# A change to a kernel

A Trainium2 kernel in raw Bass. Each change is traced through the code before it is run; then its result is given, and at the end why.

## The inputs

From the reference program:

~~~python
D_MODEL = 1024
BATCH = 1
SEQ = 512
DEPTH = 2
CTX_LEN = 256
GRID_W = 64
ROPE_BASE = 10000.0
Q_BLOCK = 128
EPS = 1e-6
NEG_INF = -1e30
MLA_HEADS = 8
MLA_Q_RANK = 384
MLA_KV_RANK = 256
MLA_NOPE = 64
MLA_ROPE = 32
MLA_V = 64
SWA_HEADS = 8
SWA_KV_HEADS = 2
SWA_HEAD_DIM = 64
WINDOW = 128
DIFF_HEADS = 8
DIFF_HALF = 64
DIFF_V = 128
N_EXPERTS = 64
N_GROUPS = 8
TOPK_GROUPS = 4
TOP_K = 8
EXPERT_FF = 256
SHARED_FF = 256
ROUTED_SCALE = 2.5
MOE_BLOCK = 128
EVEN_SPLITS = [MLA_Q_RANK, MLA_KV_RANK, MLA_ROPE, SWA_HEADS * SWA_HEAD_DIM,
               SWA_KV_HEADS * SWA_HEAD_DIM, SWA_KV_HEADS * SWA_HEAD_DIM]
EVEN_IN = sum(EVEN_SPLITS)
EVEN_OUT = MLA_HEADS * MLA_V + SWA_HEADS * SWA_HEAD_DIM
ODD_IN = DIFF_HEADS * (4 * DIFF_HALF + DIFF_V)
ODD_OUT = DIFF_HEADS * DIFF_V
N_EVEN = (DEPTH + 1) // 2
N_ODD = DEPTH // 2
kernel_name = 'hybrid_mla_swa_diffattn_moe_dit'
_drawn_inputs = setup_inputs
def setup_inputs(seed: int = 0) -> dict:
    key = jax.random.key(seed)
    ks = iter(jax.random.split(key, 32))
    D = D_MODEL
    def nrm(shape, scale=1.0):
        return jax.random.normal(next(ks), shape, jnp.float32) * scale
    def gain(shape):
        return 1.0 + nrm(shape, 0.02)
    return {
        'x': nrm((BATCH, SEQ, D)),
        'c': nrm((BATCH, D)),
        'ctx': nrm((BATCH, CTX_LEN, D)),
        'c_ctx': nrm((D,)),
        'w_ada': nrm((DEPTH, D, 6 * D), 0.5 * D ** -0.5),
        'b_ada': nrm((DEPTH, 6 * D), 0.02),
        'g_mix': gain((DEPTH, D)),
        'g_ffn': gain((DEPTH, D)),
        'wa_in': nrm((N_EVEN, D, EVEN_IN), D ** -0.5),
        'ga_q': gain((N_EVEN, MLA_Q_RANK)),
        'ga_kv': gain((N_EVEN, MLA_KV_RANK)),
        'wa_uq': nrm((N_EVEN, MLA_Q_RANK, MLA_HEADS * (MLA_NOPE + MLA_ROPE)), MLA_Q_RANK ** -0.5),
        'wa_ukv': nrm((N_EVEN, MLA_KV_RANK, MLA_HEADS * (MLA_NOPE + MLA_V)), MLA_KV_RANK ** -0.5),
        'wa_sink': nrm((N_EVEN, SWA_HEADS)),
        'wa_out': nrm((N_EVEN, EVEN_OUT, D), EVEN_OUT ** -0.5),
        'wc_in': nrm((N_ODD, D, ODD_IN), D ** -0.5),
        'lam_q1': nrm((N_ODD, DIFF_HALF), 0.1),
        'lam_k1': nrm((N_ODD, DIFF_HALF), 0.1),
        'lam_q2': nrm((N_ODD, DIFF_HALF), 0.1),
        'lam_k2': nrm((N_ODD, DIFF_HALF), 0.1),
        'gc_sub': gain((N_ODD, DIFF_V)),
        'wc_out': nrm((N_ODD, ODD_OUT, D), ODD_OUT ** -0.5),
        'w_router': nrm((DEPTH, D, N_EXPERTS), D ** -0.5),
        'b_router': nrm((DEPTH, N_EXPERTS), 0.01),
        'we_gate': nrm((DEPTH, N_EXPERTS, D, EXPERT_FF), D ** -0.5),
        'we_up': nrm((DEPTH, N_EXPERTS, D, EXPERT_FF), D ** -0.5),
        'we_down': nrm((DEPTH, N_EXPERTS, EXPERT_FF, D), EXPERT_FF ** -0.5),
        'ws_gate': nrm((DEPTH, D, SHARED_FF), D ** -0.5),
        'ws_up': nrm((DEPTH, D, SHARED_FF), D ** -0.5),
        'ws_down': nrm((DEPTH, SHARED_FF, D), SHARED_FF ** -0.5),
        'g_final': gain((D,)),
    }
def setup_inputs(seed=0):
    import zlib
    import numpy as np
    out = dict(_drawn_inputs(seed))
    spreads = {}
    factors = {'g_mix': 4.177,
     'ga_q': 8.0,
     'ga_kv': 5.122,
     'wa_sink': 8.0,
     'gc_sub': 4.933,
     'g_final': 2.775}
    for name, (base, spread) in spreads.items():
        noise = np.random.default_rng([zlib.crc32(name.encode()), seed]).standard_normal(out[name].shape)
        drawn = base * np.exp(spread * noise) if base else spread * noise
        out[name] = jnp.asarray(drawn.astype(out[name].dtype))
    for name, factor in factors.items():
        out[name] = (out[name] * factor).astype(out[name].dtype)
    return out
~~~

## The kernel

This version passes the check below. Parts that the changes do not touch are left out, as marked.

~~~python
from contextlib import ExitStack
import numpy as np
import concourse.bass as bass
from concourse import mybir
F32 = mybir.dt.float32
BF16 = mybir.dt.bfloat16
I32 = mybir.dt.int32
U32 = mybir.dt.uint32
F32R = mybir.dt.float32r
ALU = mybir.AluOpType
ACT = mybir.ActivationFunctionType
AX = mybir.AxisListType.X
P = 128
D = 1024
# ... lines 15 to 27 left out
NE, NG, TOPG, TOPK, FF = 64, 8, 4, 8, 256
# ... lines 29 to 36 left out
class Plan:
    def __init__(self, nt, caps):
# ... lines 39 to 41 left out
        self.base, at = [0] * NE, 0
# ... lines 43 to 59 left out
        left, steps = nt * P * TOPK, sorted([CB * c + 1 for c in caps] + [P] * (nt * TOPK))
# ... lines 61 to 111 left out
class Chain:
    def __init__(self, eng, sem):
        self.eng, self.sem, self.count = eng, sem, {}
    def __call__(self, ins, sem=None):
        sem = self.sem if sem is None else sem
        self.count[id(sem)] = self.count.get(id(sem), 0) + 1
        ins.then_inc(sem, 1)
        self.eng.wait_ge(sem, self.count[id(sem)])
def product(nc, acc, terms, sem=None, start=True, stop=True):
# ... lines 121 to 125 left out
    if sem is not None:
        ins.then_inc(sem, 1)
def build(nc, a, out):
    with ExitStack() as whole:
        def sb(ctx, name, shape, dt=F32, side="left"):
            return ctx.enter_context(nc.sbuf_tensor(name, shape, dt, side=side))
        def ps(ctx, name, shape, dt=F32):
            return ctx.enter_context(nc.psum_tensor(name, shape, dt))
        held = []
        def sem(name):
            held.append(nc.alloc_semaphore(name))
            return held[-1]
        def end_stage():
            nc.clear_and_free_semaphores(held)
            held.clear()
            nc.all_engine_barrier(sem_only=True)
        def dram(name, shape, dt=F32):
            return nc.dram_tensor(name, shape, dt, kind="Internal").ap()
        mod_d = dram("mod_d", [2, 2, 6 * D])
        f_d = [dram(f"f_d{l}", [NT * P, D]) for l in range(2)]
        y_d = [dram(f"y_d{l}", [nt * P * TOPK, D]) for l, nt in enumerate((NT, NL))]
# ... lines 147 to 158 left out
        def mod_rows(l, v, j):
            return mod_d[l, v:v + 1, j * D:(j + 1) * D].to_broadcast([P, D])
# ... lines 161 to 170 left out
        def bc(ap, n):
            return ap.unsqueeze(1).to_broadcast([ap.shape[0], n, ap.shape[1]])
        def bcl(ap, n):
            return ap.unsqueeze(len(ap.shape)).to_broadcast(list(ap.shape) + [n])
        def stage_front(t_, wq0):
# ... lines 176 to 178 left out
            with ExitStack() as ctx:
# ... lines 180 to 206 left out
                s_c, s_cst, s_gn, s_g = sem("B_c"), sem("B_cst"), sem("B_gn"), sem("B_g")
                s_b = sem("B_b")
                s_q0 = [sem(f"B_q0{k}") for k in range(KD)]
                s_rg = [sem(f"B_rg{i}") for i in range(RING)]
                s_hin = [sem(f"B_h{i}") for i in range(2)]
                s_hp = [sem(f"B_hp{i}") for i in range(2)]
                s_zero, s_silu, s_stp, s_sum, s_mrow, s_mt, s_mc, s_mout = (
                    sem(f"B_{n}") for n in ("zero", "silu", "stp", "sum", "mrow", "mt", "mc", "mout"))
                s_win, s_w = [sem(f"B_win{i}") for i in range(4)], sem("B_w")
                s_rt, s_an = sem("B_rt"), sem("B_an")
                s_tp, s_tev, s_aev, s_ch, s_chev = sem("B_tp"), sem("B_tev"), sem("B_aev"), sem("B_ch"), sem("B_chev")
                s_ss, s_crt, s_cn = sem("B_ss"), sem("B_crt"), sem("B_cn")
                s_dve, s_act = sem("B_dve"), sem("B_act")
# ... lines 220 to 238 left out
                with nc.Block(no_gpsimd_drain=True) as block:
                    @block.sync
                    def _(sp):
                        def rows(t):
# ... lines 243 to 258 left out
                        rows(0)
                        for k in range(1, KD):
                            sp.dma_start(wq0[:, k], w_ada(k)).then_inc(s_q0[k], 16)
                            if k == 1:
                                sp.wait_ge(s_zero, 3)
# ... lines 264 to 270 left out
                        rows(1)
# ... lines 272 to 290 left out
                    def _(pool):
                        nc.gpsimd.memset(cs[:], 0.0).then_inc(s_zero, 1)
                        nc.gpsimd.memset(bias[:], 0.0).then_inc(s_zero, 1)
                        nc.gpsimd.memset(gains[:], 0.0).then_inc(s_zero, 1)
                        pool.wait_ge(s_zero, 3)
# ... lines 296 to 308 left out
                    def _(act):
# ... lines 310 to 349 left out
                        act.wait_ge(s_zero, 3)
# ... lines 351 to 594 left out
                            ins = nc.tensor.transpose(psM[:, c * P:(c + 1) * P], mrow[:, c * P:(c + 1) * P], ident)
                        ins.then_inc(s_mt, 1)
                        for s in range(NT + 1):
                            if 1 <= s < NT:
                                turn("A", s)
                            if s >= 1:
                                chunk(s - 1, "K0")
                                chunk(s - 1, "K1")
                            if s < NT:
                                chunk(s, 0)
                            if s >= 1:
                                turn("QS", s - 1)
                            if s < NT:
                                chunk(s, 1)
                            if s >= 1:
                                turn("QM", s - 1)
                            if s < NT:
                                chunk(s, 2)
                                turn("C", s)
                            if s >= 1:
                                turn("KM", s - 1)
                            if s < NT:
                                chunk(s, 3)
                                chunk(s, "Q0")
                                chunk(s, "Q1")
        def stage_attend0(t_, o, fT, ahead):
            qmT, kmT, vM, qsT, ksT, vS = (t_[n] for n in ("qmT", "kmT", "vM", "qsT", "ksT", "vS"))
            quads = [(0, t, j) for j in range(4) for t in (0, 2)] + [(1, t, j) for t in range(NL) for j in (0, 2)]
            quads += [(0, NL, j) for j in range(4)] + [(1, t, j) for t in range(NL, NT) for j in (0, 2)]
            NQ = len(quads)
            N = 4 * NQ
            def unit(i):
                kind, t, j = quads[i // 4]
                x, s = divmod(i % 4, 2)
                return (t + x, kind, 2 * j + s) if kind == 0 else (t, kind, 2 * j + 2 * x + s)
            def keys(t, kind):
                lat = [] if t >= NL else list(range(NL)) if kind == 0 else list(range(max(0, t - 1), min(NL, t + 2)))
                return lat + list(range(NL, NT)), 512 - P * len(lat)
            def keys_of(i):
                t, kind, _ = unit(i)
                return keys(t, kind)
            oT = o[:].rearrange("p t d -> p (t d)").rearrange("p (c n) -> p c n", c=KD)
            def out_of(Q):
                kind, t, j = quads[Q]
                if kind == 0:
                    return oT[:, j, t * P:(t + 2) * P].rearrange("p (x n) -> p x n", x=2)
                return oT[:, 4 + j:6 + j, t * P:(t + 1) * P]
            with ExitStack() as ctx:
                prob = sb(ctx, "C_prob", [P, 3, NT * P])
                pT = sb(ctx, "C_pT", [P, 2, 2, NT, 2 * P])
                sink = sb(ctx, "C_sink", [P, 8])
                nsink = sb(ctx, "C_nsink", [P, 8])
                nmax = sb(ctx, "C_nmax", [P, NQ, 4])
                ssum = sb(ctx, "C_ssum", [P, NQ, 4])
                sdif = sb(ctx, "C_sdif", [P, 2, 4])
                rcp = sb(ctx, "C_rcp", [P, 4])
# ... lines 651 to 656 stand in the diff
                s_h, s_sink, s_s, s_nm, s_e = sem("C_h"), sem("C_sink_in"), sem("C_s"), sem("C_nm"), sem("C_e")
                s_t, s_pv, s_evd, s_eva = sem("C_t"), sem("C_pv"), sem("C_evd"), sem("C_eva")
                s_sd, s_se, s_o, s_dve, s_act = sem("C_sd"), sem("C_se"), sem("C_o"), sem("C_dve"), sem("C_act")
                s_rs, s_b, s_bs = sem("C_rs"), sem("C_b"), sem("C_bs")
                s_z, s_kz = sem("C_z"), sem("C_kz")
                windows = [Q for Q in range(NQ) if quads[Q][0] == 1]
                first_window = 4 * windows[0]
                def place(n, b):
                    first = (n + 1) // 2
                    return (0, b) if b < first else (1, b - first)
                with nc.Block(no_gpsimd_drain=True) as block:
                    @block.sync
                    def _(sp):
                        sp.dma_start(sink[:], a["wa_sink"][0:1, :].to_broadcast([P, 8])).then_inc(s_sink, 16)
                        sp.dma_start(h[:, 0:NL], a["x"][0].rearrange("(t p) d -> p t d", p=P)).then_inc(s_h, 16)
# ... lines 672 to 682 stand in the diff
                    @block.tensor
                    def _(pe):
                        def scores(i):
                            t, kind, hd = unit(i)
                            if i >= 2:
                                pe.wait_ge(s_e, i - 1)
                            ks, c0 = keys(t, kind)
                            if kind == 0:
                                q, kT = qmT[:, hd, t * P:(t + 1) * P], kmT[:, hd]
                            else:
                                if i == first_window:
                                    pe.wait_ge(s_kz, SKV)
                                g, j = divmod(hd, SH // SKV)
                                q, kT = qsT[:, j, t * P:(t + 1) * P], kz[:, g]
                            masks = []
                            if kind == 1 and t < NL:
                                masks = [(c0 + n * P, 0 if k < t else 1) for n, k in enumerate(ks) if k < NL and k != t]
                            if c0 < 512:
                                nc.tensor.matmul(psS[:, i % 2, c0:512], q, kT[:, ks[0] * P:ks[0] * P + 512 - c0], start=True, stop=not masks)
                            for n, (c, m) in enumerate(masks):
                                nc.tensor.matmul(psS[:, i % 2, c:c + P], ident_b[:], mask_b[:, m], start=False, stop=n == len(masks) - 1)
                            nc.tensor.matmul(psS[:, i % 2, 512:512 + CTX], q, kT[:, SEQ:], start=True, stop=True).then_inc(s_s, 1)
                        def turn(i):
                            pe.wait_ge(s_e, i + 1)
                            if i >= 1:
                                pe.wait_ge(s_evd, i)
                                pe.wait_ge(s_eva, i)
                            n = len(keys_of(i)[0])
                            for b in range(n):
                                bank, c = place(n, b)
                                ins = nc.tensor.transpose(psP[:, bank, c], prob[:, i % 3, b * P:(b + 1) * P], ident)
                            ins.then_inc(s_t, 1)
                        def values(Q, part):
                            kind, t, j = quads[Q]
                            ks, _ = keys(t, kind)
                            if part == 0:
                                pe.wait_ge(s_evd, 4 * Q + 4)
                                pe.wait_ge(s_eva, 4 * Q + 4)
                                if Q >= 2:
                                    pe.wait_ge(s_o, Q - 1)
                            c = [len(ks) * n // 4 for n in range(5)]
                            for n in range(c[part], c[part + 1]):
                                for s in range(2):
                                    hd = 2 * j + s
                                    v = vM[:, ks[n], hd * MV:(hd + 1) * MV] if kind == 0 else vS[:, ks[n], hd // 4 * SD:hd // 4 * SD + SD]
                                    ins = nc.tensor.matmul(psO[64 * s:64 * s + 64, Q % 2, 0].rearrange("p x n -> p (x n)"), v, pT[:, Q % 2, s, n],
                                                           start=(n == 0), stop=(n == len(ks) - 1))
                            if part == 3:
                                ins.then_inc(s_pv, 1)
                                pe.wait_ge(s_rs, Q + 1)
                                for x in range(2):
                                    ins = nc.tensor.transpose(psO[:, Q % 2, 1, x], rsum[:, Q % 2, 2 * x:2 * x + 2].rearrange("p s d -> p (s d)"), ident)
                                ins.then_inc(s_b, 1)
                        for i in range(N + 6):
                            if i < N:
# ... lines 738 to 792 left out
                                evac(i - 2)
                            if i % 4 == 2 and 0 <= (i - 6) // 4 < NQ:
                                sums((i - 6) // 4)
                            if i % 4 == 3 and 0 <= (i - 11) // 4 < NQ:
                                divide((i - 11) // 4)
                    @block.scalar
                    def _(act):
                        for i in range(N + 8):
                            if i < N:
                                ks, c0 = keys_of(i)
                                act.wait_ge(s_nm, i + 1)
                                if i >= 3:
                                    act.wait_ge(s_t, i - 2)
                                Q, u = divmod(i, 4)
                                nc.scalar.activation(prob[:, i % 3, 0:len(ks) * P], psS[:, i % 2, c0:512 + CTX], ACT.Exp,
                                                     bias=nmax[:, Q, u:u + 1], accum_out=ssum[:, Q, u:u + 1]).then_inc(s_e, 1)
                            if 2 <= i < N + 2:
                                j = i - 2
                                Q, x, s = j // 4, j % 4 // 2, j % 2
                                n = len(keys_of(j)[0])
                                f = (n + 1) // 2
                                act.wait_ge(s_t, j + 1)
                                if Q >= 2 and j % 4 == 0:
                                    act.wait_ge(s_pv, Q - 1)
                                nc.scalar.activation(pT[:, Q % 2, s, f:n, x * P:(x + 1) * P], psP[:, 1, 0:n - f], ACT.Copy).then_inc(s_eva, 1)
                            if i % 4 == 1 and 0 <= i // 4 - 1 < NQ and quads[i // 4 - 1][0] == 1:
                                w = windows.index(i // 4 - 1)
                                act.wait_ge(s_sd, w + 1)
                                nc.scalar.activation(sdif[:, w % 2], sdif[:, w % 2], ACT.Exp).then_inc(s_se, 1)
                            if i % 4 == 2 and 0 <= (i - 10) // 4 < NQ:
                                Q = (i - 10) // 4
                                act.wait_ge(s_b, Q + 1)
                                if Q >= 1:
                                    act.wait_ge(s_o, Q)
                                nc.scalar.activation(bsum[:], psO[:, Q % 2, 1], ACT.Copy).then_inc(s_bs, 1)
        def shared_slot(o):
            x = o[:].rearrange("p t d -> p (t d)")
            return (x[:, 2 * D:].rearrange("p (m k n) -> p m k n", m=2, k=KD), x[:, 0:2 * D].rearrange("p (k n) -> p k n", k=KF))
        def raw_in(fT, k):
            return fT[:].rearrange("p k n -> p (k n)")[:, k * D:(k + 1) * D]
        def stage_out(l, nt, o, fT, lg, sel, su, w_out_in, gain_in, ahead):
            turned = gain_in is None
            oT = o[:].rearrange("p t d -> p (t d)").rearrange("p (c n) -> p c n", c=KD)
            with ExitStack() as ctx:
                w_hi = sb(ctx, f"D{l}_wh", [P, KD, D], F32R)
                w_lo = sb(ctx, f"D{l}_wl", [P, KD, D], F32R)
                w_r = sb(ctx, f"D{l}_wr", [P, KD, NE])
                gsub = sb(ctx, f"D{l}_gs", [P, 1])
                gate = sb(ctx, f"D{l}_gate", [P, 2, D])
                fmul = sb(ctx, f"D{l}_fmul", [P, 2, D])
                fadd = sb(ctx, f"D{l}_fadd", [P, 2, D])
                oT_hi = sb(ctx, f"D{l}_oTh", [P, 2, KD, P], F32R)
                oT_lo = sb(ctx, f"D{l}_oTl", [P, 2, KD, P], F32R)
                y = sb(ctx, f"D{l}_y", [P, D])
                f = sb(ctx, f"D{l}_f", [P, 2, D])
# ... lines 848 to 858 stand in the diff
                cmp1 = spare[:, 768:768 + nt * NE].rearrange("p (t i j) -> p t i j", i=NG, j=NG)
                cmp2 = spare[:, 1152:1152 + nt * NE].rearrange("p (t i j) -> p t i j", i=NG, j=NG)
                gs = spare[:, 1536:1536 + nt * NG].rearrange("p (t g) -> p t g", g=NG)
                gm = spare[:, 1600:1600 + nt * NG]
                top8 = spare[:, 1664:1664 + nt * 8].rearrange("p (t k) -> p t k", k=8)
                w_raw = [raw_in(fT, k) if k < fT.shape[2] // P else h[:, k] for k in range(KD - 2)] + [f[:, 0], f[:, 1]]
                psT = ps(ctx, f"D{l}_psT", [P, 2, KD, P])
                psY = ps(ctx, f"D{l}_psY", [P, 2, 512])
                psR = ps(ctx, f"D{l}_psR", [P, 512])
                S = lambda n: sem(f"D{l}_{n}_s")
                s_w, s_wr, s_v, s_to, s_oT, s_y, s_yev, s_h = ahead + [S(f"w{i}") for i in range(len(ahead), KD)], S("wr"), S("v"), S("to"), S("oT"), S("y"), S("yev"), S("h")
                s_rt, s_f0, s_f, s_r, s_lg, s_act, s_dve = S("rt"), S("f0"), S("f"), S("r"), S("lg"), S("act"), S("dve")
                s_fd, s_gs, s_gsm, s_wh, s_wl, s_ol = [S("fd0"), S("fd1")], S("gs"), S("gsm"), S("wh"), S("wl"), S("ol")
                s_br, s_sig, s_sw, s_sgu = S("br"), S("sig"), [S("sw0"), S("sw1")], S("sgu")
                s_oh = S("oh")
                wgu = shared_slot(o)[0]
                held.extend(ahead)
                nv = 2 if nt > NL else 1
                uses = [] if turned else [("O", 0)]
                for t in range(nt + 1):
                    if t + 1 < nt and not turned:
                        uses.append(("O", t + 1))
                    if t >= 1:
                        uses.append(("F", t - 1))
                use = {u: n for n, u in enumerate(uses)}
                with nc.Block(no_gpsimd_drain=True) as block:
                    @block.sync
                    def _(sp):
                        if gain_in is not None:
                            sp.dma_start(gsub[:], gain_in.rearrange("(p o) -> p o", o=1)).then_inc(s_gs, 16)
                        for k in range(len(ahead), KD):
                            sp.dma_start(w_raw[k], w_out_in.rearrange("(k p) n -> p k n", p=P)[:, k]).then_inc(s_w[k], 16)
                        for dst, j in ((gate, 2), (fmul, 4), (fadd, 3)):
                            for v in range(nv):
# ... lines 893 to 902 stand in the diff
                                for i in range(2):
                                    k = slice(i * KD // 2, (i + 1) * KD // 2)
                                    sp.dma_start(wgu[:, 0, k], kview(a["ws_gate"][l])[:, k]).then_inc(s_sw[i], 16)
                                    sp.dma_start(wgu[:, 1, k], kview(a["ws_up"][l])[:, k]).then_inc(s_sw[i], 16)
                            sp.wait_ge(s_f, t + 1)
# ... lines 908 to 915 stand in the diff
                        if gain_in is not None:
                            act.wait_ge(s_gs, 16)
                            link(nc.scalar.mul(gsub[:], gsub[:], 1.0 - LAM_INIT), s_gsm)
                        def evac(kind, t):
                            if kind == "O" and turned:
                                if t >= 2:
                                    act.wait_ge(s_y, t - 1)
                                nc.scalar.activation(oT_hi[:, t % 2], oT[:, :, t * P:(t + 1) * P], ACT.Copy).then_inc(s_oh, 1)
                                return
                            n = use[kind, t]
                            act.wait_ge(s_to, n + 1)
                            if kind == "O":
                                for b in range(2):
                                    sl = slice(4 * b, 4 * b + 4)
                                    ins = nc.scalar.activation(oT_hi[:, t % 2, sl], psT[:, n % 2, sl], ACT.Copy, scale=gsub[:, 0:1])
                            else:
                                ins = nc.scalar.activation(fT[:, :, t * P:(t + 1) * P], psT[:, n % 2], ACT.Copy)
                            ins.then_inc(s_oT, 1)
                        def norm(t):
                            act.wait_ge(s_h, t + 1)
                            if t >= 1:
                                act.wait_ge(s_f0, t)
                            if t >= 2:
                                act.wait_ge(s_fd[t % 2], 16 * (t // 2))
                            link(nc.scalar.activation(f[:, t % 2], h[:, t], ACT.Square, accum_out=st[:, 0:1]))
                            nc.scalar.activation(st[:, 1:2], st[:, 0:1], ACT.Sqrt, bias=eps, scale=1.0 / D).then_inc(s_rt, 1)
                        def scores(t0, t1):
                            act.wait_ge(s_lg, t1)
                            nc.scalar.activation(lg[:, t0:t1], lg[:, t0:t1], ACT.Sigmoid).then_inc(s_sig, 1)
                        evac("O", 0)
                        for k in range(KD):
                            act.wait_ge(s_w[k], 16)
                            nc.scalar.activation(w_hi[:, k], w_raw[k], ACT.Copy).then_inc(s_wh, 1)
                        for t in range(nt + 1):
                            if t + 1 < nt:
                                evac("O", t + 1)
                            if t >= 1:
                                evac("F", t - 1)
                            if t < nt:
                                norm(t)
                            if t == nt - 2:
                                scores(0, nt - 2)
                                nc.scalar.activation(warm[:, 0:1], eps, ACT.Sqrt)
                            if t == nt - 1:
                                nc.scalar.activation(warm[:, 1:2], eps, ACT.Sigmoid)
                        scores(nt - 2, nt)
                        act.wait_ge(s_sgu, 1)
                        nc.scalar.activation(su[:, 0, 0], psY[:, 0, 0:FF], ACT.Silu)
                        nc.scalar.activation(su[:, 1, 0], psY[:, 0, FF:2 * FF], ACT.Copy)
                    @block.vector
                    def _(dve):
                        link = Chain(dve, s_dve)
                        def low(t):
                            if turned:
                                dve.wait_ge(s_oh, t + 1)
                                nc.vector.tensor_tensor(oT_lo[:, t % 2], oT[:, :, t * P:(t + 1) * P], oT_hi[:, t % 2].bitcast(F32), ALU.subtract).then_inc(s_ol, 1)
# ... lines 972 to 982 left out
                        def choose(t0, t1, n):
# ... lines 984 to 987 left out
                            big = bi[:, c].rearrange("p t (g e) -> p (t g) e", g=NG)
                            for i in range((t1 - t0) * NG):
                                ins = V.max(srt[:, t0 * NG + i], big[:, i])
                            link(ins)
                            link(V.tensor_tensor(gs[:, c].rearrange("p t g -> p (t g)"), srt[:, g, 0], srt[:, g, 1], ALU.add))
                            me = bcl(gs[:, c], NG)
                            other = gs[:, c].unsqueeze(2).to_broadcast([P, t1 - t0, NG, NG])
                            tri = cst[:, C_TRI:C_TRI + NG * NG]
                            f3 = lambda x: x.rearrange("p t i j -> p t (i j)")
                            V.tensor_tensor(cmp1[:, c], other, me, ALU.is_gt)
                            link(V.tensor_tensor(cmp2[:, c], other, me, ALU.is_equal))
                            link(V.tensor_tensor(f3(cmp2[:, c]), f3(cmp2[:, c]), bc(tri, t1 - t0), ALU.mult))
                            link(V.tensor_tensor(cmp1[:, c], cmp1[:, c], cmp2[:, c], ALU.add))
                            link(V.tensor_reduce(gm[:, g], cmp1[:, c].rearrange("p t i j -> p (t i) j"), AX, ALU.add))
                            link(V.tensor_scalar(gm[:, g], gm[:, g], float(TOPG) - 0.5, None, ALU.is_lt))
                            link(V.tensor_tensor(big, big, bcl(gm[:, g], NE // NG), ALU.mult))
                            link(V.tensor_scalar(gm[:, g], gm[:, g], -NEG, NEG, ALU.mult, ALU.add))
                            link(V.tensor_tensor(big, big, bcl(gm[:, g], NE // NG), ALU.add))
                            for t in range(t0, t1):
                                ins = V.max(top8[:, t], bi[:, t])
                            link(ins)
                            rest = f3(cmp1)
                            for t in range(t0, t1):
                                ins = V.match_replace(rest[:, t], top8[:, t], bi[:, t], -3e38)
                            link(ins)
                            link(V.tensor_tensor(sel[:, c], bi[:, c], rest[:, c], ALU.is_gt))
                        for t in range(nt):
                            v = 0 if t < NL else 1
                            if t + 1 < nt:
                                low(t + 1)
                            if t == 0:
                                dve.wait_ge(s_v, 16 * 3 * nv)
                                dve.wait_ge(s_br, 16)
                            if t == nt - 1:
                                choose(0, nt - 2, 1)
                            dve.wait_ge(s_y, t + 1)
                            if t >= 1:
                                dve.wait_ge(s_h, t)
                            for b in range(2):
                                sl = slice(512 * b, 512 * b + 512)
                                ins = nc.vector.tensor_tensor(y[:, sl], psY[:, b], gate[:, v, sl], ALU.mult)
                            ins.then_inc(s_yev, 1)
                            if t == nt - 1:
                                dve.wait_ge(s_yev, nt)
                                nc.vector.tensor_tensor(h[:, t], h[:, t], y[:], ALU.add).then_inc(s_h, 1)
                            if t >= 1:
                                logits(t - 1)
                            dve.wait_ge(s_rt, t + 1)
                            link(nc.vector.reciprocal(st[:, 2:3], st[:, 1:2]))
                            if t >= 2:
                                dve.wait_ge(s_fd[t % 2], 16 * (t // 2))
                                dve.wait_ge(s_to, use["F", t - 2] + 1)
                            nc.vector.scalar_tensor_tensor(f[:, t % 2], h[:, t], st[:, 2:3], fmul[:, v], ALU.mult, ALU.mult).then_inc(s_f0, 1)
                        dve.wait_ge(s_f0, nt)
                        nc.vector.tensor_tensor(f[:, (nt - 1) % 2], f[:, (nt - 1) % 2], fadd[:, v], ALU.add).then_inc(s_f, 1)
                        logits(nt - 1)
# ... lines 1044 to 1051 stand in the diff
                            nc.gpsimd.tensor_tensor(h[:, t], h[:, t], y[:], ALU.add).then_inc(s_h, 1)
                            pool.wait_ge(s_f0, t + 1)
                            nc.gpsimd.tensor_tensor(f[:, t % 2], f[:, t % 2], fadd[:, v], ALU.add).then_inc(s_f, 1)
                    @block.tensor
                    def _(pe):
                        def turn(kind, t):
                            n = use[kind, t]
                            if n >= 2:
                                pe.wait_ge(s_oT, n - 1)
                                if uses[n - 2][0] == "O":
                                    pe.wait_ge(s_ol, uses[n - 2][1] + 1)
                            if kind == "F":
                                pe.wait_ge(s_f, t + 1)
                                v = f[:, t % 2].rearrange("q (p k) -> q k p", k=KD)
                            else:
                                v = o[:, t].rearrange("q (k p) -> q k p", p=P)
                            for k in range(KD):
                                ins = nc.tensor.transpose(psT[:, n % 2, k], v[:, k], ident)
                            ins.then_inc(s_to, 1)
                        if not turned:
                            turn("O", 0)
                        for t in range(nt + 1):
                            if t + 1 < nt and not turned:
                                turn("O", t + 1)
                            if t < nt:
                                pe.wait_ge(s_ol, t + 1)
                                if t >= 1:
                                    pe.wait_ge(s_yev, t)
                                for k in range(KD):
                                    if t == 0:
                                        pe.wait_ge(s_wl, k + 1)
                                    for b in range(2):
                                        c, xh = slice(b * 512, (b + 1) * 512), oT_hi[:, t % 2, k]
                                        nc.tensor.matmul(psY[:, b], xh, w_hi[:, k, c], start=(k == 0), stop=False)
                                        nc.tensor.matmul(psY[:, b], xh, w_lo[:, k, c], start=False, stop=False)
                                        ins = nc.tensor.matmul(psY[:, b], oT_lo[:, t % 2, k], w_hi[:, k, c], start=False, stop=(k == KD - 1))
                                ins.then_inc(s_y, 1)
                            if t == nt:
                                pe.wait_ge(s_yev, nt)
                                for k in range(KD):
                                    if k % (KD // 2) == 0:
                                        pe.wait_ge(s_sw[k // (KD // 2)], 32)
                                    ins = nc.tensor.matmul(psY[:, 0].rearrange("p (v f) -> p v f", v=2), fT[:, k, 0:P], wgu[:, :, k], start=(k == 0), stop=(k == KD - 1))
                                ins.then_inc(s_sgu, 1)
                            if t >= 1:
                                turn("F", t - 1)
                                pe.wait_ge(s_oT, use["F", t - 1] + 1)
                                if t == 1:
                                    pe.wait_ge(s_wr, 16)
                                if t >= 2:
                                    pe.wait_ge(s_lg, t - 1)
                                for k in range(KD):
                                    ins = nc.tensor.matmul(psR[:, 0:NE], fT[:, k, (t - 1) * P:t * P], w_r[:, k], start=(k == 0), stop=(k == KD - 1))
                                ins.then_inc(s_r, 1)
                        n = use["F", nt - 1]
# ... lines 1107 to 1115 left out
        def stage_moe(l, nt, fT, lg, sel, su, o, raw):
            NB8 = nt * TOPK
# ... lines 1118 to 1125 left out
            with ExitStack() as ctx:
                S = lambda n: sem(f"E{l}_{n}_s")
                T = lambda n, shape, dt=F32: sb(ctx, f"E{l}_{n}", shape, dt)
# ... lines 1129 to 1149 left out
                tmp = T("tmp", [P, max(XB * D, 2 * TOPK * 2 * TBL)])
# ... lines 1151 to 1158 left out
                UPS = su.shape[2]
                sg, up = su[:, 0], su[:, 1]
                eq = tmp[:, 0:NB8 * NE].rearrange("p (t k e) -> p t k e", t=nt, k=TOPK)
                pay = tmp[:, 0:2 * TOPK * 2 * TBL].rearrange("p (u k c n) -> p u k c n", u=2, k=TOPK, c=2)
                onep = yb[:].rearrange("p u (k n) -> p u k n", k=TOPK)
# ... lines 1164 to 1166 left out
                oneb = flat[:, 0:TOPK * TBL].rearrange("p (k n) -> p k n", n=TBL)
# ... lines 1168 to 1171 left out
                v8, w8 = (spare[:, i * NB8:(i + 1) * NB8].rearrange("p (t k) -> p t k", k=TOPK) for i in range(2))
# ... lines 1173 to 1199 left out
                if final:
# ... lines 1201 to 1208 left out
                    PIECES, on_pe = TOPK // 2, [1, 1, 2, 2]
# ... lines 1210 to 1222 left out
                    choice_rows = y_d[1].rearrange("(t p k) d -> t p k d", p=P, k=TOPK)
# ... lines 1224 to 1241 left out
                with nc.Block(no_gpsimd_drain=True) as block:
                    @block.sync
                    def _(sp):
# ... lines 1245 to 1290 left out
                        if final:
                            for j in range(2):
                                sp.wait_ge(s_sc[j], 16 * ((NGR - KEPT - j + 1) // 2))
                            for i, (p, x) in enumerate(homes[:PIECES * NL]):
                                t, n = divmod(i, PIECES)
                                if i == PIECES:
                                    sp.wait_ge(s_gu, NGR)
                                    sp.dma_start(gate, mod_rows(l, 0, 5)).then_inc(s_v, 16)
                                    sp.dma_start(gain, a["g_final"].rearrange("(o d) -> o d", o=1).to_broadcast([P, D])).then_inc(s_v, 16)
# ... lines 1300 to 1313 left out
                    def _(pool):
# ... lines 1315 to 1322 left out
                        def rows_out(j, index, landed):
                            pool.indirect_dma_start(y_d[l], bass.IndirectOffsetOnAxis(ap=index.bitcast(U32), axis=0), yb[:, j], None,
                                                    bounds_check=nt * P * TOPK - 1, oob_is_err=False).then_inc(landed, 16)
# ... lines 1326 to 1371 left out
                    def _(pe):
# ... lines 1373 to 1389 left out
                        def table(t):
                            pe.wait_ge(s_tab, t + 1)
                            for k in range(TOPK):
                                ins = nc.tensor.matmul(psS[:, 0:2 * TBL].rearrange("p (c n) -> p c n", c=2), onep[:, t % 2, k], pay[:, t % 2, k],
                                                       start=(t == 0 and k == 0), stop=(t == nt - 1 and k == TOPK - 1))
# ... lines 1395 to 1561 left out
                    def _(act):
# ... lines 1563 to 1573 left out
                        def rows(done):
# ... lines 1575 to 1579 left out
                        def out_rows(rows, i, done):
                            nc.scalar.activation(rows.rearrange("p (b n) -> p b n", b=2), psY[:], ACT.Copy, scale=wgt[:, i]).then_inc(done, 1)
# ... lines 1582 to 1610 left out
                        with act.Fori(0, m) as x:
                            act.wait_ge(e_tx, x + 1)
                            rows(e_xa)
# ... lines 1614 to 1621 left out
                        rows(s_xa)
                        for g in range(NGR):
# ... lines 1624 to 1627 left out
                            if g + 1 < NGR:
                                act.wait_ge(s_tx, g + 2)
                                rows(s_xa)
# ... lines 1631 to 1643 left out
                    def _(dve):
# ... lines 1645 to 1696 left out
                        for t in range(nt):
                            ins = V.tensor_tensor(eq[:, t], v[:, t].unsqueeze(1).to_broadcast([P, 8, NE]), bcl(v8[:, t], NE), ALU.is_equal)
# ... lines 1699 to 1711 left out
                        t8 = tokv[:].rearrange("p (t k) -> p t k", k=TOPK)
                        link(V.tensor_scalar(t8, bcl(tok, TOPK), float(TOPK), -float(nt * P * TOPK), ALU.mult, ALU.add))
                        link(V.tensor_tensor(t8, t8, bc(cst[:, C_COL:C_COL + TOPK], nt), ALU.add))
                        dve.wait_ge(s_fold, nv)
                        for t in range(nt):
                            c = slice(t * TOPK, (t + 1) * TOPK)
                            link(V.tensor_tensor(oneb, bc(cst[:, C_COL:C_COL + TBL], TOPK), bcl(blk[:, c], TBL), ALU.is_equal))
                            if t >= 2:
                                dve.wait_ge(s_tmm, t - 1)
                            V.tensor_tensor(onep[:, t % 2], bc(cst[:, C_COL:C_COL + P], TOPK), bcl(place[:, c], P), ALU.is_equal)
# ... lines 1722 to 1726 left out
                        link(V.tensor_scalar(rowi[:], psS[:, 0:TBL], float(nt * P * TOPK), None, ALU.add))
# ... lines 1728 to 1732 left out
                        def rows(done):
# ... lines 1734 to 1737 left out
                        with dve.Fori(0, m) as x:
                            dve.wait_ge(e_tx, x + 1)
                            rows(e_xv)
# ... lines 1741 to 1743 left out
                        rows(s_xv)
                        for g in range(NGR):
                            dve.wait_ge(s_sil, g + 1)
                            product(s_mul)
                            if g + 1 < NGR:
                                dve.wait_ge(s_tx, g + 2)
                                rows(s_xv)
# ... lines 1751 to 1788 left out
        def stage_mix1(o, raw):
            with ExitStack() as ctx:
                S = lambda n: sem(f"I_{n}_s")
                T = lambda n, shape, dt=F32: sb(ctx, f"I_{n}", shape, dt)
# ... lines 1793 to 1841 left out
                rows_of = y_d[0].rearrange("(t p k) d -> t p k d", p=P, k=TOPK)
# ... lines 1843 to 1869 left out
                with nc.Block(no_gpsimd_drain=True) as block:
                    @block.sync
                    def _(sp):
# ... lines 1873 to 1883 left out
                        def rows(g):
# ... lines 1885 to 1888 left out
                        for g in range(RING):
                            rows(g)
                        for n, name in enumerate(("lam_q1", "lam_k1", "lam_q2", "lam_k2")):
                            sp.dma_start(lamv[:, n], a[name][0:1, :].to_broadcast([P, DHALF])).then_inc(s_lam, 16)
                        for g in range(RING, 3 * 4):
                            rows(g)
                        weights(EARLY, range(RAW))
                        for g in range(3 * 4, 4 * NT):
                            rows(g)
# ... lines 1898 to 2000 left out
                    def _(dve):
# ... lines 2002 to 2130 left out
                        V.tensor_tensor(ov, ov, ost[:, 0:NL - 1, LATE:DH].unsqueeze(3).to_broadcast([P, NL - 1, DH - LATE, DV]), ALU.mult)
# ... lines 2132 to 2300 left out
def kernel(**inputs):
# ... lines 2302 to 2308 left out
    for name in _INS + ["cst"]:
        x = arrays[f"in_{name}_dram"]
        args[name] = nc.dram_tensor(f"in_{name}_dram", x.shape, mybir.dt.from_np(x.dtype), kind="ExternalInput").ap()
# ... lines 2312 to 2315 left out
~~~

## The check

Each version is built for the chip and then run in the instruction-level simulator with its race detector on. The run must end, and the outputs must be finite and agree with the reference within bounds. A version can fail by a data race, a semaphore race, a deadlock, NaN or inf, wrong values, a read of memory that it has not written, or a refusal by the build. The simulator fills memory that was never written with NaN and refuses most reads of bytes that still belong to an earlier tile.

## Change 1, to the kernel above

~~~diff
--- before.py
+++ after.py
@@ -651,6 +651,9 @@
                 kz = sb(ctx, "C_kz", [P, SKV, NT * P])
                 rsum = sb(ctx, "C_rsum", [P, 2, 4, MV])
                 bsum = sb(ctx, "C_bsum", [P, 2, P])
+                zero = sb(ctx, "C_zero", [P, D // 2])
+                s_zero, s_clear = sem("C_zero_s"), sem("C_clear_s")
+                cleared = [rows[n:n + P * TOPK // 2].rearrange("(p r) (b d) -> p (r b) d", p=P, b=2) for rows in (y_d[1],) for n in range(0, rows.shape[0], P * TOPK // 2)]
                 psS = ps(ctx, "C_psS", [P, 2, 1024])
                 psP = ps(ctx, "C_psP", [P, 2, 4, P])
                 psO = ps(ctx, "C_psO", [P, 2, 2, 2, P])
@@ -672,11 +675,17 @@
                         sp.dma_start(h[:, NL:NT], a["ctx"][0].rearrange("(t p) d -> p t d", p=P)).then_inc(s_h, 16)
                         for k in range(len(ahead)):
                             sp.dma_start(raw_in(fT, k), a["wa_out"][0].rearrange("(k p) n -> p k n", p=P)[:, k]).then_inc(ahead[k], 16)
+                        sp.wait_ge(s_zero, 1)
+                        for x in cleared:
+                            sp.dma_start(x, zero[:].unsqueeze(1).to_broadcast([P, TOPK, D // 2])).then_inc(s_clear, 16)
                         sp.wait_ge(s_h, 32)
+                        sp.wait_ge(s_clear, 16 * len(cleared))
                     @block.gpsimd
                     def _(pool):
                         nc.gpsimd.memset(kz[:], 0.0).then_inc(s_z, 1)
                         pool.wait_ge(s_z, 1)
+                        nc.gpsimd.memset(zero[:], 0.0).then_inc(s_zero, 1)
+                        pool.wait_ge(s_zero, 1)
                         for g in range(SKV):
                             own = slice(SD * g, SD * g + SD)
                             nc.gpsimd.tensor_copy(kz[own, g], ksT[own]).then_inc(s_kz, 1)
@@ -848,11 +857,6 @@
                 st = sb(ctx, f"D{l}_st", [P, 3])
                 brt = sb(ctx, f"D{l}_brt", [P, NE])
                 warm = sb(ctx, f"D{l}_warm", [P, 2])
-                clear = l == 1
-                if clear:
-                    zero = sb(ctx, f"D{l}_zero", [P, D])
-                    clear_rows = y_d[l].rearrange("(c p r) d -> c p r d", p=P, r=TOPK // 2)
-                    s_zt, s_z = sem(f"D{l}_zt_s"), sem(f"D{l}_z_s")
                 spare = o[:, 0:2].rearrange("p t d -> p (t d)")
                 bi = spare[:, 0:nt * NE].rearrange("p (t e) -> p t e", e=NE)
                 srt = spare[:, 384:384 + nt * NE].rearrange("p (g e) -> p g e", e=8)
@@ -893,10 +897,6 @@
                                 sp.dma_start(dst[:, v], mod_rows(l, v, j)).then_inc(s_v, 16)
                         sp.dma_start(brt[:], a["b_router"][l:l + 1, :].to_broadcast([P, NE])).then_inc(s_br, 16)
                         sp.dma_start(w_r[:], kview(a["w_router"][l])).then_inc(s_wr, 16)
-                        if clear:
-                            sp.wait_ge(s_zt, 1)
-                            for c in range(clear_rows.shape[0]):
-                                sp.dma_start(clear_rows[c], zero[:].unsqueeze(1).to_broadcast([P, TOPK // 2, D])).then_inc(s_z, 16)
                         for t in range(nt):
                             if t == nt - 2:
                                 sp.wait_ge(s_ol, nt)
@@ -908,8 +908,6 @@
                             sp.dma_start(f_d[l][t * P:(t + 1) * P], f[:, t % 2]).then_inc(s_fd[t % 2], 16)
                         for b in range(2):
                             sp.wait_ge(s_fd[b], 16 * ((nt - b + 1) // 2))
-                        if clear:
-                            sp.wait_ge(s_z, 16 * clear_rows.shape[0])
                     @block.scalar
                     def _(act):
                         link = Chain(act, s_act)
@@ -1044,8 +1042,6 @@
                         choose(nt - 2, nt, 2)
                     @block.gpsimd
                     def _(pool):
-                        if clear:
-                            nc.gpsimd.memset(zero[:], 0.0).then_inc(s_zt, 1)
                         for t in range(nt - 1):
                             v = 0 if t < NL else 1
                             pool.wait_ge(s_yev, t + 1)
~~~

### Trace

1. The hunks, in order.
   - Attend0 allocations: new SBUF tile `C_zero` [128, 512] F32, semaphores `s_zero` and `s_clear`, and a list `cleared` of views of `y_d[1]`.
   - Attend0 SP: a wait on `s_zero`, one DMA per view, and a final wait on `s_clear`.
   - Attend0 Pool: memset of `zero`, an increment of `s_zero`, and a wait.
   - stage_out allocations: `clear`, `zero`, `clear_rows`, `s_zt` and `s_z` go.
   - stage_out SP: the clearing DMAs and their `s_zt` wait go.
   - stage_out SP tail: the `s_z` wait goes.
   - stage_out Pool: the memset of `zero` goes.

2. Shapes of `cleared`. SEQ 512 over 128 gives NL = 4, CTX 256 adds two, so NT = 6. `y_d[1]` has 4*128*8 = 4096 rows of 1024. The step is P*TOPK//2 = 512, so n = 0, 512, ..., 3584: 8 views. In each, `"(p r) (b d) -> p (r b) d"` with p=128, b=2 gives r = 4, d = 512. The merged dim has r stride 1024 and b stride 512 of size 2, hence a single stride 512 of count 8: [128, 8, 512]. Split and regroup in one expression also appears in `"p t (g e) -> p (t g) e"`. Partition p covers 4 rows, 4096 contiguous elements. First view: rows 0..511; middle view, n = 2048: rows 2048..2559; last: 3584..4095. The union is all 4096 rows with no row twice, as the old `(c p r)` with 8 chunks of r = 4 covered.

3. Is the source shape equal to it? `zero[:].unsqueeze(1).to_broadcast([P, TOPK, D // 2])` is [128, 8, 512] with a step of 0 in the middle. The destination names each element once; the Trainium skill on DMA allows a repeating source and forbids only a repeating destination. Each partition makes runs of 512 floats, 2 KiB: 128*8/16 = 64 data descriptors per engine per DMA, plus the completion one, far below 65,535. F32 to F32, no cast, so SP may issue it. Legal.

4. Comprehension scoping: the first iterable `(y_d[1],)` is evaluated in `stage_attend0`, where `y_d` is a closure variable of `build`; `rows` is bound inside the comprehension before `range(0, rows.shape[0], ...)` uses it. `for x in cleared` in SP binds a local of that function. The printed text of the stage has no other `zero`, `s_zero` or `s_clear`; `s_z` there is the kz one and keeps its own semaphore "C_z".

5. Who writes `zero` before the DMA reads it? Pool: `memset(zero[:], 0.0).then_inc(s_zero, 1)` over all 128*512. SP: `sp.wait_ge(s_zero, 1)` before the first of 8 DMAs. The only printed increment of `s_zero` is that one, value 0 to 1, and it is attached to the memset itself, so it fires on completion. No NaN bytes can be read.

6. Could the new wait close a cycle? SP reaches `s_zero` after issuing sink, x, ctx and the `ahead` loads, so none of those is delayed. Pool reaches the memset after `s_z` 1, which its own kz memset gives; it waits on nothing of SP. Pool then waits `s_zero` 1, which its own memset satisfies, and goes on to the two `tensor_copy` with `s_kz`. PE at `first_window` needs `s_kz` at SKV = 2; windows start at quad 8, unit 32, and they arrive regardless. SP then waits `s_h` 32 and `s_clear`. No other engine printed here waits on anything SP issues after the new wait. No cycle.

7. Does the Pool ordering of kz stay sound? The kz memset must precede the copies across cores: `pool.wait_ge(s_z, 1)` remains in front of both. The new memset touches other bytes, and its own wait merely delays the copies.

8. `s_clear` arithmetic: 8 DMAs of 16 give 128. SP waits `16 * len(cleared)` = 128. The skill's DMA page warns that sharing one semaphore makes intermediate counts meaningless; only the full total is waited for here, so all eight must have landed. This also protects `zero` from reuse by the next stage, and leaves the semaphore settled before `end_stage` clears it.

9. Can the clearing meet another access to `y_d[1]`? In the old code it came in stage_out of layer 1. Now it runs in layer 0's attention. Printed users of `y_d`: `rows_out` scatters to `y_d[l]`, so layer 0's MoE touches `y_d[0]`; `rows_of` in mix1 reads `y_d[0]`; `choice_rows` reads `y_d[1]` under `final`. So between attend0 and layer 1's MoE nothing printed writes `y_d[1]`, and the zeros survive. The completed wait on SP, then the stage's ending and barrier, order the clear before the later scatter. The `end_stage` calls are in unprinted lines, but stages already hand over SBUF tiles on them.

10. stage_out after removal. `s_zt` had its increment on Pool and its wait on SP; both go. `s_z` had its increments on SP and its wait on the tail; both go. The tail still waits `s_fd` for both slots. Pool's loop starts with `pool.wait_ge(s_yev, t + 1)` as before. Nothing printed in that stage still names `clear`, `zero` or `clear_rows`; the left-out lines 972 to 982 and 1107 to 1115 are unseen. For l = 0 `clear` was false, so only layer 1 changes.

11. Space: attend0 grows by 512*4 = 2048 bytes per partition; layer 1's stage_out falls by 4096. In attend0 the printed tiles are prob 9216, pT 24576, nmax and ssum 384 each, sdif 32, rcp 16, sink and nsink 32 each, kz 6144, rsum 2048, bsum 1024: 43888, and 45936 with `zero`. The inputs by use are qmT and kmT 24576 each, vM and qsT 12288 each, ksT and vS 3072 each: 79872. With h, o and fT at 24576 each, 73728, that makes 199536 of about 212992, if all are F32 and live. Constants and other residents are not printed, so the total cannot be formed; some 13 KB remains for them. The halved width of `zero` suits a tight stage, and no printed sum overflows. PSUM is unchanged.

12. Weighing. No fault was found by data order, semaphore order or shape. The riskiest new access is the set of DMAs into `y_d[1]` reading `zero`; it is closed by `sp.wait_ge(s_zero, 1)` before and `sp.wait_ge(s_clear, 16 * len(cleared))` after. The residual doubt is SBUF space in attend0. The forecast is that the version passes.

Verdict before the run: it passes the check (chance of passing: 90 in 100).

### Result

The version passed the check. It also gave the right result on a Trainium2 chip.

## Why change 1 passed

A near version failed with a data race:

~~~text
RaceCondition: Serialization hazard (Pool instruction with Q7 core 4 writing SBUF partitions 64-79 then Pool instruction with Q7 core 0 writing SBUF partitions 64-79): the earlier instruction is Pool instruction #23 and engine Pool is only synchronized with Pool instructions through #22 when the current instruction issues; two Q7 cores both reading, or both writing, the same 16 SBUF partitions at the same time can corrupt data and hang the Pool engine (seen on trn2 hardware). Make the Pool engine wait for the earlier instruction's completion before it issues the current one.
Earlier instruction:
[cut]
~~~

From that version to this one:

~~~diff
--- before.py
+++ after.py
@@ -686,4 +686,5 @@
                         pool.wait_ge(s_z, 1)
                         nc.gpsimd.memset(zero[:], 0.0).then_inc(s_zero, 1)
+                        pool.wait_ge(s_zero, 1)
                         for g in range(SKV):
                             own = slice(SD * g, SD * g + SD)
~~~

The change could most easily have broken on the Pool engine. `nc.gpsimd.memset(zero[:], 0.0)` covers 128 partitions from start 0, so core 4 writes 64-79. The copies follow: `nc.gpsimd.tensor_copy(kz[own, g], ksT[own])`. For g = 1, `own` is 64-127. Cores are counted from the operand's start, so core 0 writes 64-79. The bytes differ, but the partitions are shared by two cores. For g = 0 the start is 0, and the cores match the memset's.

`pool.wait_ge(s_zero, 1)` after the memset keeps the Pool engine from issuing the copies before the memset has completed. The near version lacks only that line. Its message names core 4, then core 0, both writing 64-79, with Pool synchronised through #22 and #23 outstanding. #23 is likely the `zero` memset, #22 the `kz` memset waited for by `s_z`, and the later instruction the g = 1 copy; the message is cut before naming them.

The deciding rule, that two cores must not write the same 16 partitions at once, comes from the message. The GPSIMD page states the related point that consecutive Pool instructions are no barrier between cores.

The clear itself is kept right by SP's waits on `s_zero` and on `s_clear` at 16 * 8 = 128.

The trace in hindsight. The forecast was right, but the wait the near run shows to matter was passed over. Step 7 is false: "its own wait merely delays the copies". That wait orders core 4's memset write to partitions 64-79 before core 0's copy to them. "Other bytes" is true but does not settle it. Step 12 therefore named the DMAs as riskiest. Steps 2, 5 and 8 rightly close the coverage of 4096 rows, the source bytes and the count of 128. The pass settles the space doubt of step 11, whose total lacked left-out residents, and the left-out lines of step 10; step 9 also rested on unprinted `end_stage` calls.

To carry over. When a Pool instruction is added before another whose operand starts at a different partition, map both to Q7 cores from each operand's start, and look for a completion wait between them even if their bytes are disjoint.
